# A change to a kernel

A Trainium2 kernel in raw Bass. Each change is traced through the code before it is run; then its result is given, and at the end why.

## The inputs

From the reference program:

~~~python
D_MODEL = 1024
BATCH = 1
SEQ = 2048
DEPTH = 2
DEC_BATCH = 1
DEC_SEQ = 512
PAST_LEN = 128
N_MIXERS = 2
EPS = 1e-6
N_MEM = 256
MEM_HEADS = 4
MEM_HDIM = 64
MEM_WIDTH = MEM_HEADS * MEM_HDIM
MLA_HEADS = 12
QK_NOPE = 64
QK_ROPE = 32
QK_HEAD = QK_NOPE + QK_ROPE
V_HEAD = 64
Q_LORA = 384
KV_LORA = 256
MLA_WIDTH = MLA_HEADS * V_HEAD
ROPE_BASE = 10000.0
Q_BLOCK = 128
CHUNK = 128
SG_GROUPS = 8
SG_WIDTH = 768
SG_GDIM = SG_WIDTH // SG_GROUPS
BRANCH = MLA_WIDTH + MEM_WIDTH
IN_A = Q_LORA + KV_LORA + QK_ROPE + MEM_WIDTH + BRANCH
IN_B = 2 * SG_WIDTH + MEM_WIDTH + BRANCH
N_A = (DEPTH + 1) // 2
N_B = DEPTH // 2
kernel_name = 'hybrid_mla_sgu_memory_encoder'
_drawn_inputs = setup_inputs
def setup_inputs(seed: int = 0) -> dict:
    key = jax.random.key(seed)
    ks = jax.random.split(key, 22)
    f = jnp.float32
    def nrm(k, shape, scale):
        return jax.random.normal(k, shape, f) * scale
    def gain(k, shape):
        return 1.0 + 0.02 * jax.random.normal(k, shape, f)
    return {
        'x_prompt': nrm(ks[0], (BATCH, SEQ, D_MODEL), 1.0),
        'x_sample': nrm(ks[1], (DEC_BATCH, DEC_SEQ, D_MODEL), 1.0),
        'mem_prompt': nrm(ks[2], (BATCH, N_MEM, D_MODEL), 1.0),
        'mem_sample': nrm(ks[3], (DEC_BATCH, N_MEM, D_MODEL), 1.0),
        'ln_g': gain(ks[4], (DEPTH, D_MODEL)),
        'w_in_a': nrm(ks[5], (N_A, D_MODEL, IN_A), D_MODEL ** -0.5),
        'a_qlat_g': gain(ks[6], (N_A, Q_LORA)),
        'a_kvlat_g': gain(ks[7], (N_A, KV_LORA)),
        'a_w_uq': nrm(ks[8], (N_A, Q_LORA, MLA_HEADS * QK_HEAD), Q_LORA ** -0.5),
        'a_w_ukv': nrm(ks[9], (N_A, KV_LORA, MLA_HEADS * (QK_NOPE + V_HEAD)), KV_LORA ** -0.5),
        'a_q_norm_g': gain(ks[10], (N_A, QK_HEAD)),
        'a_k_norm_g': gain(ks[11], (N_A, QK_HEAD)),
        'w_in_b': nrm(ks[12], (N_B, D_MODEL, IN_B), D_MODEL ** -0.5),
        'b_v_norm_g': gain(ks[13], (N_B, SG_WIDTH)),
        'b_w_s': nrm(ks[14], (N_B, SG_GROUPS, CHUNK, CHUNK), CHUNK ** -0.5),
        'b_bias': 1.0 + 0.1 * jax.random.normal(ks[15], (N_B, SG_GROUPS, CHUNK), f),
        'mem_norm_g': gain(ks[16], (DEPTH, D_MODEL)),
        'w_mem_kv': nrm(ks[17], (DEPTH, D_MODEL, 2 * MEM_WIDTH), D_MODEL ** -0.5),
        'mem_q_norm_g': gain(ks[18], (DEPTH, MEM_HDIM)),
        'mem_k_norm_g': gain(ks[19], (DEPTH, MEM_HDIM)),
        'w_out': nrm(ks[20], (DEPTH, BRANCH, D_MODEL), BRANCH ** -0.5),
    }
def setup_inputs(seed=0):
    import zlib
    import numpy as np
    out = dict(_drawn_inputs(seed))
    spreads = {}
    factors = {'ln_g': 4.082,
     'a_qlat_g': 8.0,
     'a_kvlat_g': 8.0,
     'a_q_norm_g': 8.0,
     'a_k_norm_g': 8.0,
     'b_v_norm_g': 8.0,
     'mem_norm_g': 8.0,
     'mem_q_norm_g': 8.0,
     'mem_k_norm_g': 8.0}
    for name, (base, spread) in spreads.items():
        noise = np.random.default_rng([zlib.crc32(name.encode()), seed]).standard_normal(out[name].shape)
        drawn = base * np.exp(spread * noise) if base else spread * noise
        out[name] = __import__('jax').numpy.asarray(drawn.astype(out[name].dtype))
    for name, factor in factors.items():
        out[name] = (out[name] * factor).astype(out[name].dtype)
    return out
~~~

## The kernel

This version passes the check below. Parts that the changes do not touch are left out, as marked.

~~~python
from contextlib import ExitStack
import numpy as np
import concourse.bass as bass
from concourse import mybir
ALU = mybir.AluOpType
ACT = mybir.ActivationFunctionType
AX = mybir.AxisListType
F32 = mybir.dt.float32
F32R = mybir.dt.float32r
P = 128
D = 1024
KD = D // P
PROMPT, SAMPLE, MEM = 2048, 512, 256
TOK = PROMPT + SAMPLE
TILES = TOK // P
# ... lines 16 to 121 left out
class Tile:
    def __init__(self, j, u, by=0):
        a = u + by
        self.n, self.slot, self.half, self.known = j * 2 + a, a % 2, j + a // 2, isinstance(j, int)
    def within(self, tiles):
        return not self.known or 0 <= self.n < tiles
# ... lines 128 to 452 left out
def heads(nc, K, A, ahead, keys, latT, kpe_all, qT, kT, vS):
    G, HPG = 3, 4
    H = RP // 2
    QW, NW = NH * QK, NH * NOPE
    KB = QW // P // G
    with Space(nc, "hd") as s:
# ... lines 459 to 479 left out
        stq = s.sb("stq", [QK, G, HPG, 2, P], F32R)
        stk = s.sb("stk", [P, G, 2, KB, P], F32R)
        pq = s.ps("pq", [P, G, BLK])
        pkv = s.ps("pkv", [P, G, BLK])
# ... lines 484 to 502 left out
        with nc.Block() as block:
            @block.sync
            def _(sp):
                def load_lat(t):
                    sp.dma_start(f32(lat[:, t.slot]), latT[bass.ds(t.n, 1)].rearrange(
                        "o p a n -> (o p) a n")).then_inc(lat_in[t.slot], 16)
                def store_q(t, c):
                    sp.wait_ge(q_lo, t.n * G + (c + 1))
                    sp.dma_start(qT[bass.ds(t.n, 1), c].rearrange("o d h a t -> (o d) (h a t)"),
                                 f32(stq[:, c]).rearrange("d h a t -> d (h a t)")).then_inc(q_st[c], 16)
                def store_k(t, c):
                    sp.wait_ge(k_lo, t.n * G + (c + 1))
                    sp.dma_start(kT[bass.ds(t.n, 1), c].rearrange("o p a b t -> (o p) (a b t)"),
                                 f32(stk[:, c]).rearrange("p a b t -> p (a b t)")).then_inc(k_st[c], 16)
                def store_v(t):
                    sp.wait_ge(v_lo, t.n + 1)
                    sp.dma_start(vS[bass.ds(t.n * P, P), :], f32(vst[:, t.slot]).rearrange("p h a n -> p (h a n)")
                                 ).then_inc(v_out[t.slot], 16)
                sp.dma_start(cosq[:], A["cos"]).then_inc(tabs, 16)
                sp.dma_start(sinq[:], A["sin"]).then_inc(tabs, 16)
                for n in range(4):
                    sp.dma_start(graw[:, n, :], A["g_rope"][n:n + 1, :].broadcast_to([P, RP])
                                 ).then_inc(tabs, 16)
                sp.dma_start(graw_qk[:], A["g_qk"]).then_inc(gains, 16)
                def step(j, u):
                    t, t1, t2 = Tile(j, u), Tile(j, u, -1), Tile(j, u, -2)
                    if t1.within(TILES):
                        store_v(t1)
                    if t2.within(TILES):
                        for c in range(G):
                            store_k(t2, c)
                    if Tile(j, u, 2).within(TILES):
                        sp.wait_ge(kv_mm, t.n + 1)
                        load_lat(Tile(j, u, 2))
                    if t1.within(TILES):
                        for c in range(G):
                            store_q(t1, c)
                    if t.n in (6, 10):
                        part = (t.n - 6) // 4
                        sp.wait_ge(q_st[0], 64 * (part + 1))
                        keys.load_q(sp, qT, 0, part, part)
                    if t.n in (8, 12, 16, 19):
                        last = (t.n + 1) // 4 * 4 - 4
                        sp.wait_ge(k_st[0], 16 * last)
                        keys.load_first(sp, kT, last - 4, last)
                run_tiles(DRAIN, step)
                keys.row(sp, 0, 0, 0)
            @block.tensor
            def _(pe):
                w.ready(pe, "ukv", 1)
                def turn_k(t, c):
                    if c == 0:
                        pe.wait_ge(k_sc, t.n + 1)
                        pe.wait_ge(k_rope, t.n + 1)
                    if c < 2:
                        pe.wait_ge(q_lo, t.n * G + (c + 2))
                    else:
                        pe.wait_ge(k_lo, t.n * G + 1)
                    flat = kn[:, t.slot].rearrange("p h n -> p (h n)")
                    for n in range(KB):
                        b = c * KB + n
                        m = pe.transpose(pt[c % 2][:, n, :], flat[:, b * P:(b + 1) * P], K.ident[:])
                    m.then_inc(k_turned, 1)
                def turn_q(t, c):
                    if c == 0:
                        pe.wait_ge(q_rope, t.n + 1)
                    if c < 2:
                        after(pe, k_lo, t.n * G + (c - 1))
                    else:
                        pe.wait_ge(q_lo, t.n * G + 1)
                    for n in range(HPG):
                        m = pe.transpose(pt[1 - c % 2][0:QK, n, :], qn[:, t.slot, c * HPG + n, :], K.ident[:])
                    m.then_inc(q_turned, 1)
                def maximum(n, of, c):
                    for at, piece in maxima_beside(n, of, c):
                        if at == 0:
                            pe.wait_ge(q_out, TILES)
                            pe.wait_ge(q_sq, TILES)
                            pe.wait_ge(keys.q_load[0], 32)
                        pe.wait_ge(keys.kh_load[0], 16 * (piece % 4 + 1))
                        after(pe, keys.mx_in, at - 2)
# ... lines 584 to 590 stand in the diff
                        after(pe, q_sq, t.n)
                    for c in range(G):
                        if t.within(TILES):
                            for k in range(3):
                                cs = slice(c * HPG * QK, (c + 1) * HPG * QK)
                                m = product(pe, pq[:, c, 0:HPG * QK], lat[:, t.slot, 0, k * P:(k + 1) * P],
                                            lat[:, t.slot, 1, k * P:(k + 1) * P], w.hi["uq"][:, k, cs],
# ... lines 598 to 607 stand in the diff
                    for c in range(G):
                        if t.within(TILES):
                            for k in range(2):
                                cs = slice(c * BLK, (c + 1) * BLK)
                                kk = 3 + k
                                m = product(pe, pkv[:, c, :], lat[:, t.slot, 0, kk * P:(kk + 1) * P],
                                            lat[:, t.slot, 1, kk * P:(kk + 1) * P], w.hi["ukv"][:, k, cs],
# ... lines 615 to 626 stand in the diff
                def copy_q(t, c):
                    act.wait_ge(q_turned, t.n * G + (c + 1))
                    if t.known and t.n == 0:
                        act.wait_ge(gains, 17)
                    after(act, q_st[c], t.n * 16)
                    act.activation(stq[:, c, :, 0], pt[1 - c % 2][0:QK], ACT.Copy,
                                   scale=gcol[:, 0:1]).then_inc(q_hi, 1)
                def copy_k(t, c):
                    act.wait_ge(k_turned, t.n * G + (c + 1))
                    after(act, k_st[c], t.n * 16)
                    act.copy(stk[:, c, 0, :], pt[c % 2][:, 0:KB]).then_inc(k_hi, 1)
                def value_hi(t):
                    after(act, v_out[t.slot], t.half * 16)
                    act.copy(vst[:, t.slot, :, 1, :], kv[:, :, NOPE:]).then_inc(v_hi, 1)
                def key_square(t):
                    act.wait_ge(kv_mm, t.n + 1)
                    after(act, k_red, t.n)
                    act.activation(sqk[:].rearrange("p (h n) -> p h n", h=NH), kv[:, :, 0:NOPE], ACT.Square,
                                   scale=float(QK) ** -0.5).then_inc(k_sq, 1)
                def key_out(t):
                    after(act, k_sc, t.n)
                    act.copy(ks[:], kv[:, :, 0:NOPE]).then_inc(k_out, 1)
                def query_square(t):
                    act.wait_ge(q_mm, t.n + 1)
                    after(act, q_red, t.n)
                    act.activation(sqq[:].rearrange("p (g n) -> p g n", g=G), pq[:, :, 0:HPG * QK],
                                   ACT.Square, scale=float(QK) ** -0.5).then_inc(q_sq, 1)
                def query_out(t):
                    after(act, q_sc, t.n)
                    act.copy(qs[:].rearrange("p (g h) n -> p g (h n)", g=G),
                             pq[:, :, 0:HPG * QK]).then_inc(q_out, 1)
                kv = pkv[:].rearrange("p g (h n) -> p (g h) n", h=HPG)
                def step(j, u):
                    t, t1, t2 = Tile(j, u), Tile(j, u, -1), Tile(j, u, -2)
                    if t1.within(TILES):
                        key_square(t1)
                        key_out(t1)
                        value_hi(t1)
                    if t2.within(TILES):
                        for c in range(G):
                            copy_k(t2, c)
                    if t.within(TILES):
                        query_square(t)
                    if t1.within(TILES):
                        copy_q(t1, 0)
                    if t.within(TILES):
                        query_out(t)
                    if t1.within(TILES):
                        copy_q(t1, 1)
                        copy_q(t1, 2)
                run_tiles(DRAIN, step)
            @block.gpsimd
            def _(pool):
                gb = lambda n, a, b: graw[:, n:n + 1, a:b].broadcast_to([P, TILES, b - a])
                pool.wait_ge(tabs, 16 * 6)
                pool.tensor_tensor(tmpa[:], cosq[:], gb(0, 0, RP), ALU.mult).then_inc(made, 1)
                pool.tensor_tensor(tmpb[:], sinq[:], gb(1, 0, RP), ALU.mult).then_inc(made, 1)
                def key_tables(part):
                    ts, base = slice(part * PART, (part + 1) * PART), TABLES + part * PART_TABLES
                    cos, sin, rope, pe_rows = cosq[:, ts], sinq[:, ts], krope[:, ts], kpe_all[:, ts]
                    gains_of = lambda n: graw[:, n:n + 1, 0:RP].broadcast_to([P, PART, RP])
                    pool.wait_ge(made, base)
                    pool.tensor_tensor(cos, cos, gains_of(2), ALU.mult).then_inc(made, 1)
                    pool.tensor_tensor(sin, sin, gains_of(3), ALU.mult).then_inc(made, 1)
                    pool.wait_ge(made, base + 2)
                    pool.tensor_tensor(rope, pe_rows, cos, ALU.mult).then_inc(made, 1)
                    pool.wait_ge(made, base + 3)
                    pool.tensor_tensor(cos[:, :, 0:H], pe_rows[:, :, H:RP], sin[:, :, 0:H],
                                       ALU.mult).then_inc(made, 1)
                    pool.tensor_tensor(cos[:, :, H:RP], pe_rows[:, :, 0:H], sin[:, :, H:RP],
                                       ALU.mult).then_inc(made, 1)
                    pool.wait_ge(made, base + 5)
                    pool.tensor_tensor(rope, rope, cos, ALU.add).then_inc(made, 1)
                def query_root(t):
                    pool.wait_ge(q_mean, t.n + 1)
                    pool.tensor_tensor(rstd[:, 0, :], mean[:, 0, :], K.mhalf[:, 0:NH],
                                       ALU.pow).then_inc(q_rstd, 1)
                def query_rope(t):
                    pool.wait_ge(q_sc, t.n + 1)
                    if t.n == 0:
# ... lines 707 to 721 left out
                def key_rope(t):
                    pool.wait_ge(k_rstd, t.n + 1)
                    pool.wait_ge(made, TABLES + (t.n // PART + 1) * PART_TABLES)
                    after(pool, k_turned, (t.n - 1) * G)
# ... lines 726 to 729 left out
                def step(j, u):
                    t = Tile(j, u)
# ... lines 732 to 743 left out
            def _(dve):
# ... lines 745 to 748 left out
                def low_q(t, c):
                    dve.wait_ge(q_hi, t.n * G + (c + 1))
# ... lines 751 to 753 left out
                def low_k(t, c):
                    dve.wait_ge(k_hi, t.n * G + (c + 1))
                    dve.tensor_tensor(stk[:, c, 1, :, :], pt[c % 2][:, 0:KB], f32(stk[:, c, 0, :, :]),
                                      ALU.subtract).then_inc(k_lo, 1)
                def maxima(n, of, c):
                    for at, piece in maxima_beside(n, of, c):
                        dve.wait_ge(keys.mx_mm, at + 1)
                        dve.tensor_reduce(keys.mx[:, 0, piece:piece + 1], pq[:, at % G, :], AX.X, ALU.max
# ... lines 762 to 775 left out
                def key_scale(t):
                    dve.wait_ge(k_rstd, t.n + 1)
                    dve.wait_ge(k_out, t.n + 1)
                    after(dve, k_turned, (t.n - 1) * G)
# ... lines 780 to 789 left out
                def query_scale(t):
                    dve.wait_ge(q_rstd, t.n + 1)
                    after(dve, q_turned, (t.n - 1) * G)
# ... lines 793 to 795 left out
                def step(j, u):
                    t, t1, t2 = Tile(j, u), Tile(j, u, -1), Tile(j, u, -2)
                    if t1.within(TILES):
# ... lines 799 to 801 left out
                    if t2.within(TILES):
                        low_k(t2, 0)
                    maxima(t.n, "k", 0)
                    if t1.within(TILES) and t1.n > 0:
                        value_lo(t1)
                    if t2.within(TILES):
# ... lines 808 to 811 left out
                    if t.within(TILES):
                        query_mean(t)
                    if t1.within(TILES):
# ... lines 815 to 820 left out
                    if t.within(TILES):
# ... lines 822 to 862 left out
def attention(nc, K, keys, flow, mem_rows, qT, kT, vS, omix, sums_out):
# ... lines 864 to 867 left out
    with Space(nc, "at") as s:
# ... lines 869 to 918 left out
        with nc.Block() as block:
# ... lines 920 to 980 left out
            def _(pe):
# ... lines 982 to 997 left out
                def maximum(c, pieces):
                    for n in pieces:
                        if n == 0:
                            pe.wait_ge(q_load[c.quad], c.turn * 32 + 32)
                            pe.wait_ge(kh_load[c.kv], keys_loaded(c))
                        after(pe, mx_in, c.mx0 + (n - 1))
                        qn, kb = (n, c.part) if c.sample else (n // 4, n % 4)
                        pe.matmul(mxp[n % 2][:], qt[0:QK, c.quad, 0, qn * P:(qn + 1) * P],
                                  kt[c.kv][0:QK, 0, kb * BLK:(kb + 1) * BLK], start=True,
                                  stop=True).then_inc(mx_mm, 1)
# ... lines 1008 to 1034 left out
                maximum(c0.ahead(1), range(Chunk.LEAD - 16))
# ... lines 1036 to 1038 left out
                def step(c):
                    nxt, prev = c.ahead(1), before(c, 1)
                    for t in range(c.pairs):
# ... lines 1042 to 1045 left out
                        maximum(*max_pieces(c, t))
# ... lines 1047 to 1241 left out
def gate_memory(nc, K, plan, following, g_k, g_q, hT, flow, layer, mem_rows, omix, sgT, sums=None, inv_s=None):
# ... lines 1243 to 1249 left out
    with Space(nc, name) as s:
# ... lines 1251 to 1299 left out
        with nc.Block() as block:
# ... lines 1301 to 1359 left out
            def _(pe):
# ... lines 1361 to 1408 left out
                def turn_q(i):
                    pe.wait_ge(normed, i + 1)
                    if i == 0:
                        pe.wait_ge(k_lo, 4 * MEM_TILES)
                    after(pe, ql, 2 * i)
                    after(pe, o_in, 2 * (i // TB))
                    for n in range(2):
                        m = pe.transpose(t_ps[:, n, :], qn[:, n * P:(n + 1) * P], K.ident[:])
                    m.then_inc(turned, 1)
# ... lines 1418 to 1444 left out
                def rest(b):
                    i = TB * b
                    turn_q(i + 1)
# ... lines 1448 to 1459 left out
                def step(b):
# ... lines 1461 to 1463 left out
                    turn_q(i)
# ... lines 1465 to 1480 left out
                turn_q(0)
# ... lines 1482 to 1572 left out
            def _(dve):
# ... lines 1574 to 1630 left out
                def maximum(i):
                    dve.wait_ge(scored, i + 1)
                    dve.tensor_reduce(top[:], s_ps[:], AX.X, ALU.max).then_inc(top_in, 1)
                    dve.wait_ge(top_in, i + 1)
                    after(dve, exps, i * MH)
                    dve.tensor_scalar(ntop[:], top[:], -SC, None, ALU.mult).then_inc(ntop_in, 1)
# ... lines 1637 to 1660 left out
                def step(b):
# ... lines 1662 to 1668 left out
                    maximum(i)
                    q_low(i + 1)
                    divide(i)
                    maximum(i + 1)
# ... lines 1673 to 2245 left out
~~~

## The check

Each version is built for the chip and then run in the instruction-level simulator with its race detector on. The run must end, and the outputs must be finite and agree with the reference within bounds. A version can fail by a data race, a semaphore race, a deadlock, NaN or inf, wrong values, a read of memory that it has not written, or a refusal by the build. The simulator fills memory that was never written with NaN and refuses most reads of bytes that still belong to an earlier tile. The race detector takes semaphore waits and drains, with what follows from them, as order. Queue order serves between TensorE's matmuls and transposes, except in the row-tile case below; on another engine it does not order a compute instruction's write after an earlier compute instruction's read, whatever the distance. It also counts as data races, when nothing orders them, two engines on one PSUM bank and 32-partition quadrant, reads included; two matmuls from different row tiles of one tiling mode into one bank and quadrant; and two Pool instructions in which different Q7 cores both read or both write the same 16 partitions, the cores being counted from each operand's start partition. A wait on an engine's compute instruction covers its earlier compute instructions. Most reads of SBUF or PSUM bytes last written under another tensor's name are refused, padding included.

## Change 1, to the kernel above

~~~diff
--- before.py
+++ after.py
@@ -584,7 +584,7 @@
                         pe.matmul(pq[:, at % G, :], keys.q[0:QK, 0, 0, piece // 4 * P:(piece // 4 + 1) * P],
                                   keys.k0[0:QK, 0, piece % 4 * BLK:(piece % 4 + 1) * BLK], start=True, stop=True
                                   ).then_inc(keys.mx_mm, 1)
-                def queries(t, k_behind):
+                def queries(t, q_behind, k_behind):
                     if t.within(TILES):
                         pe.wait_ge(lat_in[t.slot], t.half * 16 + 16)
                         after(pe, q_out, t.n)
@@ -598,10 +598,12 @@
                                             w.lo["uq"][:, k, cs], k == 0, k == 2)
                             if c == G - 1:
                                 m.then_inc(q_mm, 1)
-                        if k_behind.within(TILES):
-                            turn_k(k_behind, c)
-                        maximum(t.n, "k", c)
-                def keys_values(t, q_behind):
+                        if c == 0 and q_behind.within(TILES):
+                            turn_q(q_behind, G - 1)
+                        if c > 0 and k_behind.within(TILES):
+                            turn_k(k_behind, c - 1)
+                        maximum(*((t.n - 1, "q", G - 1) if c == 0 else (t.n, "k", c - 1)))
+                def keys_values(t, k_behind, q_behind):
                     if t.within(TILES):
                         after(pe, k_out, t.n)
                         after(pe, v_lo, t.n)
@@ -615,12 +617,14 @@
                                             w.lo["ukv"][:, k, cs], k == 0, k == 1)
                             if c == G - 1:
                                 m.then_inc(kv_mm, 1)
-                        if q_behind.within(TILES):
-                            turn_q(q_behind, c)
-                        maximum(t.n, "q", c)
+                        if c == 0 and k_behind.within(TILES):
+                            turn_k(k_behind, G - 1)
+                        if c > 0 and q_behind.within(TILES):
+                            turn_q(q_behind, c - 1)
+                        maximum(*((t.n, "k", G - 1) if c == 0 else (t.n, "q", c - 1)))
                 def step(j, u):
-                    queries(Tile(j, u), Tile(j, u, -2))
-                    keys_values(Tile(j, u), Tile(j, u, -1))
+                    queries(Tile(j, u), Tile(j, u, -2), Tile(j, u, -2))
+                    keys_values(Tile(j, u), Tile(j, u, -2), Tile(j, u, -1))
                 run_tiles(DRAIN, step)
             @block.scalar
             def _(act):
~~~

### Trace

**Step 1. The hunks.**
- Hunk 1: `queries` gains `q_behind`. Its products write `pq`; they wait on `lat_in`, `q_out`, `q_sq`.
- Hunk 2: after uq product c=0 come `turn_q(q_behind, 2)` and `maximum(t.n-1,"q",2)`. After c=1,2 come `turn_k(.., c-1)` and `maximum(t.n,"k",c-1)`. These touch `pt`, `qn`, `kn`, `q_turned`, `k_turned`, `mx_mm`.
- Hunk 3: after ukv c=0 come `turn_k(.., 2)` and `maximum(t.n,"k",2)`. After c=1,2 come `turn_q(.., c-1)` and `maximum(t.n,"q",c-1)`.
- Hunk 4: the step passes tiles t-2, t-2, then t-2, t-1.

**Step 2. TensorE order, before and after, step t.**
Before: U0 k0 U1 k1 U2 k2 V0 q0 V1 q1 V2 q2, with k of tile t-2 and q of tile t-1. After: U0 q2(t-2) U1 k0 U2 k1 V0 k2 V1 q0(t-1) V2 q1(t-1), and q2(t-1) follows U0(t+1). The tile of the moved turn is right: `Tile(j,u,-2)` in step t+1 is t-1. The sequence of turns alone is k0 k1 k2 q0 q1 q2 in both, so the counts in `q_turned` and `k_turned` keep their meaning. Only products have moved ahead of one turn each.

**Step 3. The pt halves.**
k0, k1, k2 use pt[0], pt[1], pt[0]; q0, q1, q2 use pt[1], pt[0], pt[1]. For t=5, q2 of tile 3 waits `q_lo >= 3*3+1 = 10`, the low pass of q0(3), which last used pt[1]. k0(3) waits `q_lo >= 11`, q1(3) on pt[0]. k1(3) waits 12, q2(3) on pt[1]. k2(3) waits `k_lo >= 10`. q0(4) waits `k_lo >= 11` and q1(4) waits 12. Each names the previous user of its half. `low_k` reads the same half, after `k_hi`, so its completion also covers the ScalarE read. No bank is shared without order here.

**Step 4. Is qn or kn overwritten before a delayed turn?**
q2(t-2) now runs in step t and reads slot t%2, the slot that `query_scale(t)` refills. That writer has `after(dve, q_turned, (t.n - 1) * G)`: for t=5 it needs 12, tiles 0 to 3 fully turned, q2(3) included. Scaling precedes `query_rope(5)`, which waits `q_sc >= 6`. For keys, `key_scale(t)` waits `k_turned >= (t-1)*3`, and `key_rope` does too. The slots are held. `q_rope` for q2 was awaited at c=0 on the same queue.

**Step 5. Can U0(t) block the delayed q2(t-2)?**
U0(5) needs `q_out >= 5` and `q_sq >= 5`. ScalarE step 4 runs square(4), copy_q(3,0), query_out(4), copy_q(3,1), copy_q(3,2). The needed query_out(4) stands before copy_q(3,2), and of the turns of tile 3 copy_q(3,0) needs only q0(3), issued in TensorE step 4. None is q2(3). Had copy_q(3,2) stood before query_out(4), this would be a cycle; the printed order rules it out.
The latents for tile 5 are loaded in sync step 3, behind store_v(2), store_k(1,*) and `kv_mm >= 4`. Sync step 2 before it contains store_q(1,2), whose turn follows U0(3); of the latents that needs only lat 3, loaded in sync step 1. No circle.

**Step 6. Can V0(t) block k2(t-2)?**
V0(5) waits `k_out >= 5` and `v_lo >= 5`. On ScalarE, key_square(4), key_out(4) and value_hi(4) head step 5, after copy_q(3,2), whose q2(3) now precedes V0(5). value_hi(4) precedes the copy_k calls. On VectorE, `value_lo(t1)` for t1.n > 0 follows low_k(3,0) and maxima("k",0), and stands before the next `t2` group. low_k(3,0) needs k0(3), issued after U1(5). If key_scale(4) also precedes it, its `k_turned >= 9` ends with tile 2. k2(3) is not needed. The three lines before low_k(3,0) are left out; nothing printed makes them need k2(3).
For t=1, value_lo(0) stands in an unprinted place, but V0(1) was already ahead of every turn of q0(0), and no key turn exists then.

**Step 7. The PSUM accumulators.**
U0(t) overwrites pq only after `q_out` and `q_sq` have reached t. V0 waits `k_out` and `v_lo`; key_square is earlier on ScalarE than key_out, so that wait covers it, and value_lo follows value_hi. Transposes between products write `pt`, not pq or pkv. An interrupted group is not an issue, since each product finishes its k loop before a turn. The Trainium skill says a first_mm clears bits only in its own bank and quadrants.

**Step 8. First trips.**
t=0: both behind tiles are out of range; `maximum(-1,"q",2)` is asked. t=1: q2 of tile -1 is skipped, k of -1 is skipped, q0(0) and q1(0) run. t=2: q2(0) waits `q_lo >= 1`, then k0(0) waits 2, whose turn q1(0) was in step 1. Sound. `maxima_beside` is left out, so its result at -1 is not visible.

**Step 9. Drain.**
Steps 20 and 21 issue no products. Step 20: q2(18), k0..k2(18), q0(19), q1(19). Step 21: q2(19), k0..k2(19). Tile 19 is completed in both counts, since the old key turns already required step 21. `t.within` guards only the products, so these turns still run.
The maxima keep their order among turns, and VectorE's maxima order is unchanged. Even if the first stands at (19,"q",2), it now runs in step 20, where no product of tile 20 touches pq. Its reuse is held by `after(pe, keys.mx_in, at - 2)` over three banks.

**Step 10. Is a maximum lost?**
In the last step the slot (last,"q",2) is no longer issued by TensorE. If `maxima_beside` gives it a piece and VectorE asks for it, `mx_mm` falls short. That function and `DRAIN` are left out. The last turn is k2(19) in step 21, so slots beside q turns of tile 20 have nothing to stand beside. No printed line shows a piece there.

**Step 11. Weighing.**
No printed line yields a race or a cycle. The riskiest new access is the late read of qn by q2(t-2), closed by `after(dve, q_turned, (t.n - 1) * G)`. The riskiest progress point is U0 ahead of q2, closed by query_out preceding copy_q(…,1) on ScalarE. The remaining doubt is the unissued last maximum, which would be a hang. The forecast is a pass.

Verdict before the run: it passes the check (chance of passing: 79 in 100).

### Result

The version passed the check. It also gave the right result on a Trainium2 chip.

## Why change 1 passed

A near version deadlocked:

~~~text
DeadlockException: Deadlock detected!
simulate(): machine quiescent with 6 timeline(s) still parked — deadlock:
  Core 0: ACT waits for PE, PE waits for ACT.
  Core 0: ACT is stuck at I-5434 (EventSemaphore, just before kernel.py:636): hd_q_turned (Sem182) is 54 and must be >= 55. PE I-4783 (Matmult, kernel.py:574) would add 1, but comes 14 instructions after I-4767, where PE is stuck; 5 more instructions would add to it.
  Core 0: PE is stuck at I-4767 (EventSemaphore, just before kernel.py:584): hd_q_out (Sem180) is 19 and must be >= 20. ACT I-5437 (TensorCopy, kernel.py:660) would add 1, but comes 2 instructions after I-5434, where ACT is stuck.
[cut]
~~~

From that version to this one:

~~~diff
--- before.py
+++ after.py
@@ -603,5 +603,5 @@
                         if c > 0 and k_behind.within(TILES):
                             turn_k(k_behind, c - 1)
-                        maximum(t.n, "k", c)
+                        maximum(*((t.n - 1, "q", G - 1) if c == 0 else (t.n, "k", c - 1)))
                 def keys_values(t, k_behind, q_behind):
                     if t.within(TILES):
@@ -622,5 +622,5 @@
                         if c > 0 and q_behind.within(TILES):
                             turn_q(q_behind, c - 1)
-                        maximum(t.n, "q", c)
+                        maximum(*((t.n, "k", G - 1) if c == 0 else (t.n, "q", c - 1)))
                 def step(j, u):
                     queries(Tile(j, u), Tile(j, u, -2), Tile(j, u, -2))
~~~

The change is safe because each maximum moved with its turn. When `at == 0`, `maximum` executes `pe.wait_ge(q_out, TILES)`, so TensorE stops until the copy `query_out(19)` is done. ScalarE issues that copy after `copy_q(18, 0)`, which needs `q_turned` at 18*3+1 = 55, from `turn_q` of tile 18, c=0.

The near version had already moved that turn behind the c=1 ukv product, but kept `maximum(t.n, "q", c)`. Its message matches: ACT has `hd_q_turned` 54 and needs 55, and PE has `hd_q_out` 19 and needs 20. The missing Matmult is 14 instructions after PE's wait, while the copy is 2 after ACT's. The first maximum likely stood at (19, "q", 0), between the c=0 product and the delayed turn. `maxima_beside` is not printed, so that slot is an inference.

In the passing version, `maximum(*((t.n, "k", G - 1) if c == 0 else (t.n, "q", c - 1)))` puts the (19, "q", 0) slot at c=1, after `turn_q(q_behind, c - 1)`. Turn 55 is issued first, ACT proceeds, and `q_out` reaches 20. The deciding rule comes from the code and the message: on an in-order queue, a wait must not precede the instruction that its producer needs.

The trace in hindsight. Steps 5 and 6 rightly clear the product waits, but the deciding risk was missed: no step examines `pe.wait_ge(q_out, TILES)` in `maximum`. Step 11 is false in calling U0 ahead of q2 "The riskiest progress point"; the near run stops at the first maximum's wait for `q_out` 20, before turn 55. Step 9's "Its reuse is held by `after(pe, keys.mx_in, at - 2)`" is true between maxima, but it leaves out that the first one is held by `q_out` and `q_sq` at 20. Step 9's "`t.within` guards only the products" is false: it also guards the `lat_in`, `q_out`, `k_out` and `v_lo` waits. Steps 6, 8, 9 and 10 rest partly on left-out lines; the pass settles the lost-maximum and tile -1 doubts.

To carry over. When turns are delayed behind products on an in-order queue, check every other wait left between the old and new place, including one taken only once such as `if at == 0`, against what its producer's queue must finish first.
